# A change to a kernel

A Trainium2 kernel in Tile. Each change is traced through the code before it is run; then its result is given, and at the end why.

## The inputs

From the reference program:

~~~python
D_MODEL = 1024
BATCH = 1
SEQ = 512
DEPTH = 1
CONV_DIM = D_MODEL
CONV_KERNEL = 31
SSM_EXPAND = 2
SSM_DIM = SSM_EXPAND * D_MODEL
SSM_HEAD_DIM = 64
SSM_HEADS = SSM_DIM // SSM_HEAD_DIM
SSM_GROUPS = 4
SSM_STATE = 128
SSM_CONV = 4
SSM_CHUNK = 128
SSM_BC = 2 * SSM_GROUPS * SSM_STATE
FFN_DIM = 2816
FFN_CONV = 3
DN_ALPHA = (2 * DEPTH) ** 0.25
DN_BETA = (8 * DEPTH) ** -0.25
LN_EPS = 1e-5
RMS_EPS = 1e-5
IN_SIZES = (2 * CONV_DIM, SSM_DIM, SSM_DIM + SSM_BC, SSM_HEADS, D_MODEL, D_MODEL)
IN_DIM = sum(IN_SIZES)
DEPTH_2 = 2
N_META = 16
MIX_WIDTH = D_MODEL
ATTN_WIDTH = MIX_WIDTH // 2
CONV_WIDTH = MIX_WIDTH - ATTN_WIDTH
HEAD_DIM = 64
N_Q_HEADS = ATTN_WIDTH // HEAD_DIM
N_KV_HEADS = 2
GROUP = N_Q_HEADS // N_KV_HEADS
KV_WIDTH = N_KV_HEADS * HEAD_DIM
CONV_GROUPS = 8
CONV_K = 3
WINDOW = 128
BLOCK = 128
LEAD_PAD = BLOCK - N_META
ROPE_THETA = 500000.0
ROT_DIM = HEAD_DIM // 4
D_FF = 4 * D_MODEL
IN_WIDTH = ATTN_WIDTH + 2 * KV_WIDTH + 3 * CONV_WIDTH
def setup_inputs(seed=0):
    out = dict(first_inputs(seed))
    for name, value in second_inputs(seed + 1).items():
        if name != "x":
            out[name + "_2"] = value
    return out
def setup_inputs(seed=0):
    import zlib
    import numpy as np
    out = dict(_drawn_inputs(seed))
    spreads = {}
    factors = {'conv_dw_b': 4.177,
     'conv_ln_g': 3.74,
     'conv_ln_b': 7.72,
     'ssm_conv_b': 6.191,
     'ssm_d': 6.994,
     'ssm_norm_w': 3.715,
     'ffn_dw_b': 6.411,
     'sinks_2': 8.0}
    for name, (base, spread) in spreads.items():
        noise = np.random.default_rng([zlib.crc32(name.encode()), seed]).standard_normal(out[name].shape)
        drawn = base * np.exp(spread * noise) if base else spread * noise
        out[name] = __import__('jax').numpy.asarray(drawn.astype(out[name].dtype))
    for name, factor in factors.items():
        out[name] = (out[name] * factor).astype(out[name].dtype)
    return out
~~~

## The kernel

This version passes the check below. Parts that the changes do not touch are left out, as marked.

~~~python
from contextlib import ExitStack
import numpy as np
import concourse.bass as bass
import concourse.tile as tile
from concourse import mybir
from concourse._compat import with_exitstack
F32 = mybir.dt.float32
F32R = mybir.dt.float32r
BF16 = mybir.dt.bfloat16
I32 = mybir.dt.int32
AF = mybir.ActivationFunctionType
ALU = mybir.AluOpType
AX = mybir.AxisListType
PSUM = bass.MemoryType.PSUM
ALPHA = float(2.0 ** 0.25)
SHUF = list(range(8, 16)) + list(range(0, 8)) + list(range(16, 32))
VEC = [
    ("ln_in_g", 0, 8), ("ln_in_b", 0, 8), ("conv_dw_w", 0, 248), ("conv_dw_b", 0, 8),
    ("conv_ln_g", 0, 8), ("conv_ln_b", 0, 8), ("ssm_conv_w", 0, 96), ("ssm_conv_b", 0, 24),
    ("ssm_norm_w", 0, 16), ("ssm_d", 0, 16), ("ssm_dt_bias", 0, 1), ("ssm_a_log", 0, 1),
    ("ln1_g", 0, 8), ("ln1_b", 0, 8), ("ffn_dw_w", 0, 132), ("ffn_dw_b", 0, 44),
    ("ln2_g", 0, 8), ("ln2_b", 0, 8),
# ... lines 23 to 27 left out
VOFF = {}
NV = 0
# ... lines 30 to 32 left out
C_ID, C_ONE = 0, 128
C_COS, C_SIN = 256, 256 + 528
NC32 = 256 + 2 * 528
B_ID, B_SSD, B_ATT, B_SEL = 0, 128, 256, 512
# ... lines 37 to 39 left out
SEGX = [(16, 256, 128, 2), (272, 256, 128, 2)]
CH = 16
NBLK = 8 * 72 + 64 + 128 + 64 + 8 * 44 + 22 * 12 + 2 * (8 * 18 + 64 + 8 * 32 + 32 * 8 + 16 * 4)
NCHUNK = (NBLK + CH - 1) // CH
class Weights:
    def __init__(self, g, src, order):
        self.g, self.src, self.order = g, src, order
        self.raw, self.units, self.held = {}, {}, set()
        self.loaded = self.done = 0
    def hold(self, skip, n):
        u = (len(self.order) + 7) // 8 + skip
        assert u >= self.done, (u, self.done)
        self.held |= set(range(u, u + n))
    def load(self, parts):
        g, c = self.g, self.loaded
        self.loaded += 1
        r = self.raw[c] = g.wraw.tile([128, 2, 8, 128], F32, tag="raw", name="raw")
        src = self.src[c].rearrange("p (u k m) -> p u k m", u=2, k=8)
        n = 2 // parts
        for i in range(0, 2, n):
            g.dma(g.nc.sync, r[:, i:i + n], src[:, i:i + n])
            yield
    def _ahead(self, unit):
# ... lines 63 to 66 left out
        while self.done < min(2 * self.loaded, unit + (HAH if self.done in self.held else AHEAD)):
# ... lines 68 to 71 left out
            else:
                hi = g.whi.tile([128, 8, 128], F32R, tag="whi", name="whi")
                lo = g.wlo.tile([128, 8, 128], F32R, tag="wlo", name="wlo")
# ... lines 75 to 79 left out
    def take(self, desc):
        n = len(self.order)
        assert n < NBLK
        if n % 8 == 0:
            with self.g.tc.high_priority(offset=PRIO if n else P0):
                self._ahead(n // 8)
            self.units.pop(n // 8 - 1, None)
        self.order.append(desc)
        hi, lo = self.units[n // 8]
        return hi[:, n % 8], lo[:, n % 8]
# ... lines 90 to 92 left out
def block_kernel(ctx, tc, xin, meta, wst, wdt, vec, c32, c16, out, order):
# ... lines 94 to 96 left out
    pool = lambda n, b, **k: ctx.enter_context(tc.tile_pool(name=n, bufs=b, **k))
# ... lines 98 to 103 left out
    def A(name, dt=F32R):
        return new(pa, [128, 2, 528], dt, "A", name)
    def F(name, dt=F32):
        tag = FTAG.get(name, "Fe")
        return new(pfs[tag], [128, 528], dt, tag, name)
    turn = {"side": True, "pm": 0, "px": 0}
    def PM(name="pm"):
        turn["pm"] += 1
        z = not turn["side"] and turn["pm"] % 3 == 0
        return new(pz if z else pm, [128, 512], F32, "pz" if z else "pm", name)
    def PX(name="px"):
        turn["px"] += 1
        z = turn["side"] and turn["px"] % 2 == 0
        return new(pz if z else px, [128, 512], F32, "pz" if z else "px", name)
    def S(shape, name, dt=F32):
        return sm.tile(shape, dt, tag=name, name=name)
    DEP = mybir.DependencyInfo(mybir.DependencyClass.NoSync, mybir.DependencyReason.DATA)
    tags, taken, last_in = {}, set(), {}
    def new(pool_, shape, dt, tag, name):
        t = pool_.tile(shape, dt, tag=tag, name=name)
        tags[t.tensor.name] = tag
        return t
    def first(r, o):
        n = o.tensor.name
        if n in tags and n not in taken:
            taken.add(n)
            tag = tags[n]
            if tag in last_in:
                tc.add_manual_dep(r.ins, last_in[tag], DEP, reason="slot order")
            last_in[tag] = r.ins.name
        return r
    def tt(o, a, b, op):
        return first(nc.vector.tensor_tensor(o, a, b, op=op), o)
    def stt(o, a, c, b, op0, op1):
        return first(nc.vector.scalar_tensor_tensor(o, a, c, b, op0=op0, op1=op1), o)
    def ts(o, a, c, d, **k):
        return first(nc.vector.tensor_scalar(o, a, c, d, **k), o)
    def act(o, a, f, **k):
        return first(nc.scalar.activation(o, a, f, **k), o)
    def acopy(o, a):
        return first(nc.scalar.copy(o, a), o)
    def mmul(o, a, b, start, stop):
        r = first(nc.tensor.matmul(o, a, b, start=start, stop=stop), o)
        return r
    def transpose(o, a, i):
        return first(nc.tensor.transpose(o, a, i), o)
    def dma(q, o, a):
        return first(q.dma_start(o, a), o)
    def memset(o, v):
        return first(nc.vector.memset(o, v), o)
    g.dma = dma
    g.tt, g.act_copy, g.A = tt, acopy, A
    tasks = []
    def start(gen, every=0):
        t = [gen, every, every / 2]
        if every:
            tasks.append(t)
        else:
            finish(t)
        return t
    def finish(t):
        for _ in t[0]:
            pass
        if t in tasks:
            tasks.remove(t)
    def tick():
        for t in list(tasks):
            t[2] += 1
            while t[2] >= t[1]:
                t[2] -= t[1]
                if next(t[0], tasks) is tasks:
                    tasks.remove(t)
                    break
    cc = const.tile([128, C_COS], F32, tag="cc", name="cc")
    cb16 = const.tile([128, NC16], BF16, tag="cb16", name="cb16")
    vv = const.tile([128, NV], F32, tag="vv", name="vv")
# ... lines 180 to 192 left out
    ident, ones = (cc[:, o:o + 128] for o in (C_ID, C_ONE))
    identb = cb16[:, B_ID:B_ID + 128]
    mask_ssd = cb16[:, None, B_SSD:B_SSD + 128].to_broadcast([128, 4, 128])
    mask_att = cb16[:, B_ATT:B_ATT + 256]
    sel = cb16[:, B_SEL:B_SEL + 32]
    def V(name, i=0, l=0):
        o = VOFF[name, l] + i
        return vv[:, o:o + 1]
    mhalf = const.tile([128, 4], F32, tag="mhalf", name="mhalf")
    nc.vector.memset(mhalf, -0.5)
    def rsqrt(v, p, n):
        y = S([128, 4], "rs_y")[:p, :n]
        nc.gpsimd.tensor_tensor(y, v, mhalf[:p, :n], op=ALU.pow)
        return y
    def colsum(acc, tk, nt):
        ps = PX("pcs")
        with tc.high_priority(offset=-LATE):
            for j in range(nt):
                mmul(ps[:tk, j:j + 1], acc[:, j * tk:(j + 1) * tk], ones[:, 0:1], start=True,
                     stop=True)
        return ps[:tk, :nt]
    def meansq(acc, tk, nt, width, eps):
        ps = colsum(acc, tk, nt)
        v = S([128, 4], "msv")[:tk, :nt]
        if isinstance(eps, float):
            ts(v, ps, 1.0 / width, eps, op0=ALU.mult, op1=ALU.add)
        else:
            stt(v, ps, 1.0 / width, eps, op0=ALU.mult, op1=ALU.add)
        return v
    def rstd_bcast(acc, tk, nt, width, eps):
        v = meansq(acc, tk, nt, width, eps)
        r = rsqrt(v, tk, nt)
        ps = PX("pbc")
        with tc.high_priority(offset=-LATE2):
            for j in range(nt):
                mmul(ps[:, j * tk:(j + 1) * tk], r[:, j:j + 1].to_broadcast([tk, 128]),
                     ident[:tk, :tk], start=True, stop=True)
        return ps[:, 0:nt * tk]
    def split(dst, src):
        acopy(dst[0], src)
        tt(dst[1], src, dst[0].bitcast(F32), op=ALU.subtract)
    def gemm(acts, name, segs, mt, kt0=0):
        pss = [PM() for _ in segs]
        n = len(acts)
        for k in range(n):
            hi, lo = ws.take((name, kt0 + k, mt))
            for p, (c0, cn) in zip(pss, segs):
                mmul(p[:, :cn], hi, acts[k][:, 0, c0:c0 + cn], start=(k == 0), stop=False)
                mmul(p[:, :cn], hi, acts[k][:, 1, c0:c0 + cn], start=False, stop=False)
            for p, (c0, cn) in zip(pss, segs):
                mmul(p[:, :cn], lo, acts[k][:, 0, c0:c0 + cn], start=False, stop=(k == n - 1))
            tick()
        return [p[:, :cn] for p, (c0, cn) in zip(pss, segs)]
    def gemm_ko(acts, name, ms):
        pss = [PM() for _ in ms]
        for k, x in enumerate(acts):
            for m, p in zip(ms, pss):
                hi, lo = ws.take((name, k, m))
                mmul(p, hi, x[:, 0, 0:512], start=(k == 0), stop=False)
                mmul(p, hi, x[:, 1, 0:512], start=False, stop=False)
                mmul(p, lo, x[:, 0, 0:512], start=False, stop=(k == len(acts) - 1))
        return pss
    def gemm_ab(acts, name, ms, segs, evac, then=None, kt0=0, first=None, again=False, bank=False,
                ko=False):
        n = len(acts)
        blk, pss = {}, {}
        def part(m, si, ks):
            c0, cn = segs[si][:2]
            if bank:
                if m not in pss:
                    pss[m] = PM()
                p = pss[m][:, si * cn:(si + 1) * cn]
            else:
                if (m, si) not in pss:
                    pss[m, si] = PM()
                p = pss[m, si][:, :cn]
            for k in ks:
                if (m, k) not in blk or again:
                    blk[m, k] = ws.take((name, kt0 + k, m))
                hi, lo = blk[m, k]
                mmul(p, hi, acts[k][:, 0, c0:c0 + cn], start=(k == 0), stop=False)
                mmul(p, hi, acts[k][:, 1, c0:c0 + cn], start=False, stop=False)
                mmul(p, lo, acts[k][:, 0, c0:c0 + cn], start=False, stop=(k == n - 1))
                tick()
            if ks[-1] == n - 1:
                evac(m, si, pss[m] if bank else p)
        k0 = {}
        if first is not None:
            for m in ms[:first[0]]:
                part(m, 0, range(first[1]))
                k0[m] = first[1]
            first[2]()
        for si in range(2):
            if ko:
# ... lines 287 to 289 left out
            else:
                for m in ms:
                    part(m, si, range(0 if si else k0.get(m, 0), n))
            if si == 0 and then is not None:
                then()
    class Sum:
        def __init__(self, cn, late=0):
            self.late = late
            self.t, self.cn, self.n, self.prev = F("sum")[:, :cn], cn, 0, None
        def square(self, x):
            self.flush()
            if self.n == 0:
                act(self.t, x, AF.Square)
            else:
                self.prev = F("sq")[:, :self.cn]
                act(self.prev, x, AF.Square)
            self.n += 1
        def flush(self):
            if self.prev is not None:
                with tc.high_priority(offset=-self.late):
                    tt(self.t, self.t, self.prev, op=ALU.add)
                self.prev = None
            return self.t
    ALL = [(0, 512)]
    def layer_norm(tiles, seg, cb, acc=None):
        c0, cn, tk, nt = seg
        sl = slice(c0, c0 + cn)
        if acc is None:
            acc = F("lnacc")[:, :cn]
            tt(acc, tiles[0][:, sl], tiles[1][:, sl], op=ALU.add)
# ... lines 320 to 322 left out
        mu = PX("pmu")[:, :cn]
        mmul(mu, ones, acc, start=True, stop=True)
        sq = Sum(cn)
        for i in range(8):
            x = tiles[i][:, sl]
            stt(x, mu, -1.0 / 1024, x, op0=ALU.mult, op1=ALU.add)
            sq.square(x)
            yield
# ... lines 331 to 337 left out
    def run(gen):
        for _ in gen:
            pass
    hA = [A(f"h{i}") for i in range(8)]
    st = S([128, 4, 2, 6], "bst")
    mv = S([128, 4, 2], "bmv")
    lv = S([128, 4], "lnv")
    lr, nm = S([128, 4], "lnr"), S([128, 4], "lnm")
    zero4 = S([128, 4], "zero4")
    nc.vector.memset(zero4, 0.0)
    for q in range(4):
        with tc.high_priority(offset=STP * (5 - q)):
            for j in range(2):
                nc.vector.bn_stats(st[:, q, j, :], xr[q][:, j * 512:(j + 1) * 512])
            nc.vector.bn_aggr(mv[:, q, :], st[:, q].rearrange("p a b -> p (a b)"))
            o = slice(q, q + 1)
            ts(lv[:, o], mv[:, q, 1:2], 1e-5, None, op0=ALU.add)
            tc.keep_in_program_order(nc.gpsimd.tensor_tensor(lr[:, o], lv[:, o], mhalf[:, 0:1], op=ALU.pow))
            if q < 3:
                nc.gpsimd.tensor_tensor(nm[:, o], mv[:, q, 0:1], lr[:, o], op=ALU.mult)
                nc.gpsimd.tensor_tensor(nm[:, o], zero4[:, o], nm[:, o], op=ALU.subtract)
                act(xr[q], xr[q], AF.Identity, scale=lr[:, o], bias=nm[:, o])
            else:
                x0, x1 = (xr[q][:, j * 512:(j + 1) * 512] for j in range(2))
                ts(x0, x0, mv[:, q, 0:1], lr[:, o], op0=ALU.subtract, op1=ALU.mult)
                ts(x1, x1, mv[:, q, 0:1], lr[:, o], op0=ALU.subtract, op1=ALU.mult)
    xts = []
    for f in range(9):
        if f < 8:
            ps = PX("ptr")
            for q in range(4):
                transpose(ps[:, q * 128:(q + 1) * 128], xr[q][:, f * 128:(f + 1) * 128], ident)
            t = F("xt")[:, 0:512]
            act(t, ps, AF.Identity, scale=V("ln_in_g", f), bias=V("ln_in_b", f))
            xts.append(t)
        if f:
            h_ = hA[f - 1]
            if f % 2:
                first(nc.vector.tensor_copy(h_[:, 0, 0:512], xts[f - 1]), h_)
            else:
                acopy(h_[:, 0, 0:512], xts[f - 1])
            tt(h_[:, 1, 0:512], xts[f - 1], h_[:, 0, 0:512].bitcast(F32), op=ALU.subtract)
    for name, n in (("conv_dw_w", 248), ("conv_ln_g", 8), ("conv_ln_b", 8), ("ssm_conv_w", 96),
                    ("ssm_conv_b", 24), ("ffn_dw_w", 66), ("ffn_dw_b", 22)):
        o = VOFF[name, 0]
        ts(vv[:, o:o + n], vv[:, o:o + n], 0.5, None, op0=ALU.mult)
    vts, cts = {}, {}
    def conv31(i):
        v = vts[i]
        if i % 2 == 0:
            cts["t"] = A(f"c{i}", F32)
        c = cts[i] = cts["t"][:, i % 2, 0:512]
        act(c, v, AF.Identity, scale=V("conv_dw_w", i * 31 + 30), bias=V("conv_dw_b", i))
        with tc.high_priority(offset=-CONV):
            for j in range(29, -1, -1):
                s = 30 - j
                stt(c[:, s:], v[:, :512 - s], V("conv_dw_w", i * 31 + j), c[:, s:],
                    op0=ALU.mult, op1=ALU.add)
    def glu(i):
        if i == 0:
            pa_, pg_ = gemm_ko(hA, "w_in", (0, 8))
        else:
            pa_, = gemm(hA, "w_in", ALL, i)
            pg_, = gemm(hA, "w_in", ALL, 8 + i)
        if i % 2 == 0:
            vts["t"] = A(f"v{i}", F32)
        v = vts["t"][:, i % 2, 0:512]
        act(v, pg_, AF.Tanh, scale=0.5)
        stt(v, v, 1.0, pa_, op0=ALU.add, op1=ALU.mult)
        vts[i] = v
        conv31(i)
    DT = {}
    def time_steps():
        raw = A("wdt", F32).rearrange("p a b -> p (a b)")[:, 0:1024]
        dma(nc.scalar, raw, wdt)
        wh, wl = (A(f"wdt{j}").rearrange("p a b -> p (a b)")[:, 0:1024] for j in range(2))
        split((wh, wl), raw)
        ps = PM("pdt")
        for k in range(8):
            sl = slice(k * 128, (k + 1) * 128)
            mmul(ps, wh[:, sl], hA[k][:, 0, 0:512], start=(k == 0), stop=False)
            mmul(ps, wh[:, sl], hA[k][:, 1, 0:512], start=False, stop=False)
            mmul(ps, wl[:, sl], hA[k][:, 0, 0:512], start=False, stop=(k == 7))
        yield
        w = lambda name: F(name)[:, 0:128]
        x, e, u, s = w("dtx"), w("dte"), w("dtu"), w("dts")
        for c in range(4):
            q = slice(32 * c, 32 * c + 32)
            act(x[q], ps[q, c * 128:(c + 1) * 128], AF.Identity, bias=V("ssm_dt_bias")[q])
        stt(e, x, -1.0, x, op0=ALU.mult, op1=ALU.max)
        act(e, e, AF.Exp, scale=-1.0)
        ts(u, e, 2.0, None, op0=ALU.add)
        nc.vector.reciprocal(u, u)
        tt(s, e, u, op=ALU.mult)
        tt(e, s, s, op=ALU.mult)
        ts(u, e, 1.0 / 17, 1.0 / 15, op0=ALU.mult, op1=ALU.add)
        for n in (13, 11, 9, 7, 5, 3, 1):
            tt(u, u, e, op=ALU.mult)
            ts(u, u, 1.0 / n, None, op0=ALU.add)
        tt(u, u, s, op=ALU.mult)
        ts(x, x, 0.0, None, op0=ALU.max)
        stt(x, u, 2.0, x, op0=ALU.mult, op1=ALU.add)
        ah = S([128, 1], "ahead")
        act(ah, V("ssm_a_log"), AF.Exp)
        ts(s, x, ah, -1.0, op0=ALU.mult, op1=ALU.mult)
        memset(e, 0.0)
        nc.vector.tensor_tensor_scan(u, s, e, 0.0, op0=ALU.add, op1=ALU.add)
        yield
        tok = const.tile([128, 4, 4, 32], F32, tag="tok", name="tok")
        dtT, nacs, dtds, cd = (tok[:, i] for i in range(4))
        pt = PX("pdt2")
        transpose(pt[:, 0:128], x, ident)
        transpose(pt[:, 128:256], u, ident)
        pv = pt[:, 0:256].rearrange("p (i c h) -> p i c h", i=2, c=4)
        first(nc.vector.tensor_copy(dtT, pv[:, 0]), dtT)
        ts(nacs, pv[:, 1], -1.0, None, op0=ALU.mult)
        ahl = F("ahl", BF16)[:, 0:512]
        b16 = F("dtb", BF16)[:, 0:128]
        memset(ahl[96:128], 0.0)
        for p in range(3):
            for c in range(4):
                acopy(ahl[32 * p:32 * p + 32, c * 128:(c + 1) * 128], u[32 * c:32 * c + 32])
            if p < 2:
                acopy(b16, u)
                tt(u, u, b16, op=ALU.subtract)
        yield
        pl = PX("plast")
        mmul(pl[:, 0:128], ident[:, 127:128].to_broadcast([128, 128]), nacs.rearrange("p c h -> p (c h)"), start=True, stop=True)
        plv = pl[:, 0:128].rearrange("p (c h) -> p c h", c=4)
        act(cd, plv, AF.Exp, scale=-1.0)
        tt(dtds, nacs, plv, op=ALU.subtract)
        act(dtds, dtds, AF.Exp)
        tt(dtds, dtT, dtds, op=ALU.mult)
        DT["t"] = ahl, dtT, nacs, dtds, cd
    XG, YN = {}, {}
    def xbc_tile(m, dst):
        ps, = gemm(hA, "w_in", ALL, 32 + m)
        act(dst, ps, AF.Identity, scale=V("ssm_conv_w", m * 4 + 3), bias=V("ssm_conv_b", m))
        for j in (2, 1, 0):
            s = 3 - j
            stt(dst[:, s:], ps[:, :512 - s], V("ssm_conv_w", m * 4 + j), dst[:, s:],
                op0=ALU.mult, op1=ALU.add)
        th = F("th")[:, 0:512]
        act(th, dst, AF.Tanh)
        stt(dst, th, 1.0, dst, op0=ALU.add, op1=ALU.mult)
    def ssd_in(gr):
        bc = A(f"bc{gr}", F32)
        xbc_tile(16 + gr, bc[:, 0, 0:512])
        xbc_tile(20 + gr, bc[:, 1, 0:512])
        xs = [A(f"x{gr}_{j}", F32) for j in range(2)]
        for j in range(4):
            xbc_tile(4 * gr + j, xs[j // 2][:, j % 2, 0:512])
        XG[gr] = (bc, xs)
    def ssd_core(gr):
        ahl, dtT, nacs, dtds, cd = DT["t"]
        bc, xs_ = XG[gr]
        bT, cT = bc[:, 0, 0:512], bc[:, 1, 0:512]
        pcb = PX("pcb")
        for c in range(4):
            sl = slice(c * 128, (c + 1) * 128)
            mmul(pcb[:, sl], bT[:, sl], cT[:, sl], start=True, stop=True)
        cbs = F("cbs")[:, 0:512]
        acopy(cbs, pcb)
        pbt = PX("pbt")
        for c in range(3):
            transpose(pbt[:, c * 128:(c + 1) * 128], bT[:, c * 128:(c + 1) * 128], ident)
        btok = F("btok")[:, 0:384]
        acopy(btok, pbt[:, 0:384])
        pend = []
        def flush():
            while pend:
                pend.pop(0)()
        for hf in range(2):
            X = xs_[hf]
            h0 = 8 * gr + 4 * hf
            xt = A("xt", F32).rearrange("p a b -> p (a b)")[:, 0:1024].rearrange("p (c f) -> p c f", c=4)
            xd = A("xd", F32).rearrange("p a b -> p (a b)")[:, 0:768].rearrange("p (c f) -> p c f", c=3)
            pr = A("pr", F32).rearrange("p a b -> p (a b)")[:, 0:768].rearrange("p (c f) -> p c f", c=3)
            v4 = lambda ap: ap.rearrange("p c (h q) -> p c h q", h=4)
            for cp in range(2):
                pt = PX("ptx")
                for c in range(2):
                    for t in range(2):
                        cs = (2 * cp + c) * 128
                        transpose(pt[:, (2 * c + t) * 128:(2 * c + t + 1) * 128],
                                            X[:, t, cs:cs + 128], ident)
                pv = pt.rearrange("p (c h q) -> p c h q", c=2, h=4)
                bb = lambda a, n: a[:, 2 * cp:2 * cp + n, h0:h0 + 4, None].to_broadcast([128, n, 4, 64])
                tt(v4(xt[:, 2 * cp:2 * cp + 2]), pv, bb(dtT, 2), op=ALU.mult)
                n = 2 if cp == 0 else 1
                tt(v4(xd[:, 2 * cp:2 * cp + n]), pv[:, 0:n], bb(dtds, n), op=ALU.mult)
            yield
            flush()
            for c in range(3):
                ps = PX("pst")[:, 0:256]
                mmul(ps, btok[:, c * 128:(c + 1) * 128], xd[:, c, :], start=True, stop=True)
                if c == 0:
                    acopy(pr[:, 0, :], ps)
                else:
                    pq = pr[:, c, :].rearrange("p (h q) -> p h q", h=4)
                    tt(pq, pr[:, c - 1, :].rearrange("p (h q) -> p h q", h=4),
                       cd[:, c, h0:h0 + 4, None].to_broadcast([128, 4, 64]), op=ALU.mult)
                    tt(pr[:, c, :], pr[:, c, :], ps, op=ALU.add)
            yield
            for t in range(2):
                h = h0 + 2 * t
                pE = PX("pE")[:, 0:384]
                for r in range(2):
                    mmul(pE[64 * r:64 * r + 64], sel[:, h + r:h + r + 1].to_broadcast([128, 64]),
                         ahl[:, 128:512], start=True, stop=True)
                e = F("e")[:, 0:384]
                act(e, pE, AF.Exp)
                po = PX("po")[:, 0:384]
                for c in range(3):
                    mmul(po[:, c * 128:(c + 1) * 128], pr[:, c, 128 * t:128 * t + 128],
                         cT[:, (c + 1) * 128:(c + 2) * 128], start=True, stop=True)
                tt(e, e, po, op=ALU.mult)
                x_ = X[:, t, 0:512]
                d = V("ssm_d", 4 * gr + 2 * hf + t)
                stt(x_[:, 128:512], x_[:, 128:512], d, e, op0=ALU.mult, op1=ALU.add)
                act(x_[:, 0:128], x_[:, 0:128], AF.Copy, scale=d)
                decs = []
                for r in range(2):
                    pA = PX("pA")
                    mmul(pA, sel[:, h + r:h + r + 1].to_broadcast([128, 128]), ahl, start=True,
                         stop=False)
                    mmul(pA, identb, mask_ssd, start=False, stop=True)
                    dec = F("dec")[:, 0:512]
                    for c in range(4):
                        sl = slice(c * 128, (c + 1) * 128)
                        act(dec[:, sl], pA[:, sl], AF.Exp, bias=nacs[:, c, h + r:h + r + 1])
                    if r == 0:
                        flush()
                    tt(dec, dec, cbs, op=ALU.mult)
                    decs.append(dec)
                    if r == 0:
                        yield
                def products(t=t, decs=decs, xt=xt, x_=x_):
                    py = PX("py")
                    for c in range(4):
                        sl = slice(c * 128, (c + 1) * 128)
                        for r in range(2):
                            hc = 64 * (2 * t + r)
                            mmul(py[64 * r:64 * r + 64, sl], xt[:, c, hc:hc + 64], decs[r][:, sl],
                                 start=True, stop=True)
                    tt(x_, x_, py, op=ALU.add)
                pend.append(products)
                yield
        flush()
    def ssd_gate(gr):
        _, xs_ = XG.pop(gr)
        acc = F("zacc")[:, 0:512]
        for j in range(4):
            ps, = gemm(hA, "w_in", ALL, 16 + 4 * gr + j)
            y = xs_[j // 2][:, j % 2, 0:512]
            th = F("zth")[:, 0:512]
            act(th, ps, AF.Tanh, scale=0.5)
            stt(th, th, 1.0, ps, op0=ALU.add, op1=ALU.mult)
            stt(y, th, 0.5, y, op0=ALU.mult, op1=ALU.mult)
            if j == 0:
                act(acc, y, AF.Square)
# ... lines 599 to 603 left out
    def ssd_norm(gr, acc, xs_):
        r = rstd_bcast(acc, 128, 4, 512, 1e-5)
        for j in range(4):
            y = xs_[j // 2][:, j % 2, 0:512]
            stt(y, y, V("ssm_norm_w", 4 * gr + j), r, op0=ALU.mult, op1=ALU.mult)
            yn = A(f"yn{gr}_{j}")
            split((yn[:, 0, 0:512], yn[:, 1, 0:512]), y)
            YN[4 * gr + j] = yn
            yield
    CN = {}
    def conv_norm():
        def cb(i):
            x = cts[i]
            w = F("cw")[:, 0:512]
            act(w, x, AF.Identity, scale=V("conv_ln_g", i), bias=V("conv_ln_b", i))
            act(x, x, AF.Tanh, scale=V("conv_ln_g", i), bias=V("conv_ln_b", i))
            stt(x, x, 1.0, w, op0=ALU.add, op1=ALU.mult)
            CN[i] = A(f"cn{i}")
            split((CN[i][:, 0, 0:512], CN[i][:, 1, 0:512]), x)
            del cts[i]
        yield from layer_norm([cts[i] for i in range(8)], (0, 512, 128, 4), cb)
    gate = {}
    def gate_tile(which, m):
        pg, = gemm(hA, "w_in", ALL, 56 + 8 * which + m)
        if which == 1:
            t = F("gb")[:, 0:512]
        else:
            if m % 2 == 0:
                gate["t"] = A(f"ga{m}", F32)
            t = gate["t"][:, m % 2, 0:512]
        act(t, pg, AF.Tanh, scale=0.5)
        gate[which, m] = t
    part = {}
    def ssm_out(half, m):
        ps, = gemm([YN[8 * half + k] for k in range(8)], "w_ssm_out", ALL, m, kt0=8 * half)
        if half == 0:
            if m % 2 == 0:
                part["t"] = A(f"part{m}", F32)
            part[m] = part["t"][:, m % 2, 0:512]
            acopy(part[m], ps)
        else:
            t = gate.pop((1, m))
            tt(part[m], part[m], ps, op=ALU.add)
            stt(part[m], t, 1.0, part[m], op0=ALU.add, op1=ALU.mult)
    mix = []
    def conv_out(m):
        ps, = gemm([CN[k] for k in range(8)], "w_conv_out", ALL, m)
        t = gate.pop((0, m))
        stt(t, t, 1.0, ps, op0=ALU.add, op1=ALU.mult)
        tt(t, t, part[m], op=ALU.add)
        x = A(f"mix{m}")
        act(x[:, 0, 0:512], t, AF.Copy, scale=0.5)
        stt(x[:, 1, 0:512], t, 0.5, x[:, 0, 0:512].bitcast(F32), op0=ALU.mult, op1=ALU.subtract)
        mix.append(x)
    for i in range(8):
# ... lines 659 to 688 left out
    finish(n)
    turn["side"] = False
    t = start(conv_norm(), EV['cn'])
    for m in range(8):
# ... lines 693 to 699 left out
    RS = {}
    def residual(m, si, ps):
        if m % 2 == 0 and si == 0:
            RS["t"] = A(f"r{m}", F32)
        if si == 0:
            RS[m] = RS["t"][:, m % 2, :]
        c0, cn = SEG512[si][:2]
        r = RS[m][:, 16 + c0:16 + c0 + cn]
        s = hA[m].bitcast(F32)
        stt(r, s[:, 0, c0:c0 + cn], ALPHA, ps, op0=ALU.mult, op1=ALU.add)
        stt(r, s[:, 1, c0:c0 + cn], ALPHA, r, op0=ALU.mult, op1=ALU.add)
        if m == 0:
            RS["acc", si] = F("racc")[:, 0:256]
# ... lines 713 to 716 left out
    def x_seg(si):
        c0, cn, tk, nt = SEG512[si]
        return 16 + c0, cn, tk, nt
    def ln1(si):
        c0, cn, _, _ = SEG512[si]
        def cb(i):
            x = RS[i][:, 16 + c0:16 + c0 + cn]
            hi, lo = hA[i][:, 0, c0:c0 + cn], hA[i][:, 1, c0:c0 + cn]
            act(hi, x, AF.Identity, scale=V("ln1_g", i), bias=V("ln1_b", i))
            ts(x, x, V("ln1_g", i), V("ln1_b", i), op0=ALU.mult, op1=ALU.add)
            tt(lo, x, hi.bitcast(F32), op=ALU.subtract)
        yield from layer_norm([RS[i] for i in range(8)], x_seg(si), cb, RS["acc", si])
    ws.hold(8, 6)
    pend = []
    gemm_ab(mix, "w_o", range(8), SEG512, residual, lambda: pend.append(start(ln1(0), EV['ln1'])))
    pend.append(start(ln1(1)))
    def conv3(dst, ps, m):
        act(dst, ps, AF.Identity, scale=V("ffn_dw_w", m * 3 + 2), bias=V("ffn_dw_b", m))
        for j in (1, 0):
            s = 2 - j
            stt(dst[:, s:], ps[:, :512 - s], V("ffn_dw_w", m * 3 + j), dst[:, s:],
                op0=ALU.mult, op1=ALU.add)
    ff, cgs = [], {}
    def up_evac(m, si, ps):
        if si == 0:
            return
        if m < 22:
# ... lines 744 to 746 left out
            act(th, cg, AF.Tanh)
            stt(cg, th, 1.0, cg, op0=ALU.add, op1=ALU.mult)
        else:
            cv = F("cv")[:, 0:512]
# ... lines 751 to 759 left out
        ps, = gemm(hA, "w_ffn_up", ALL, m)
        up_evac(m, 1, ps)
    def pre_tile(i, nxt, sl, sq):
        gain, l, dst = nxt["gain"], nxt["layer"], nxt["acts"]
        x, hi, lo = h[i][:, sl], dst[i][:, 0, sl], dst[i][:, 1, sl]
        act(hi, x, AF.Copy, scale=V(gain, i, l))
        stt(lo, x, V(gain, i, l), hi.bitcast(F32), op0=ALU.mult, op1=ALU.subtract)
        sq.square(x)
    def pre_scale(sq, si, seg, nxt):
        c0, cn, tk, nt = seg
        sq.flush()
        yield
        if nxt["square"]:
            v = meansq(sq.t, tk, nt, 1024, 1e-6)
            nxt["eps", si] = S([128, 4], "eps")[:tk, :nt]
            stt(nxt["eps", si], v, 1e-6, v, op0=ALU.mult, op1=ALU.mult)
        else:
            acopy(nxt["rb"][:, c0:c0 + cn], rstd_bcast(sq.t, tk, nt, 1024, 1e-6))
# ... lines 778 to 780 left out
        sl = slice(seg[0], seg[0] + seg[1])
        sq = Sum(264, SUML)
        def cb(i):
            act(h[i][:, c0:c0 + cn], h[i][:, c0:c0 + cn], AF.Identity, scale=V("ln2_g", i),
                bias=V("ln2_b", i))
            if si == 0:
                dma(nc.sync, h[i][:, 0:16], meta[:, i * 16:(i + 1) * 16])
            pre_tile(i, pre, sl, sq)
# ... lines 789 to 792 left out
        sl = slice(c0, c0 + cn)
# ... lines 794 to 809 left out
        sl = slice(c0, c0 + cn)
# ... lines 811 to 904 left out
    def operand(gain, layer, square, acts):
        return {"gain": gain, "layer": layer, "square": square, "acts": acts[:8],
                "rb": None if square else F("rb")}
# ... lines 908 to 910 left out
        ps, = gemm(ff, "w_ffn_down", [(16, 512)], m)
        for si in range(2):
            residual(m, si, ps[:, 256 * si:256 * si + 256])
    def begin_ln2():
        h.extend(RS[i] for i in range(8))
        pend.append(start(ln2(0), EV['ln2']))
# ... lines 917 to 920 left out
    for l in range(2):
# ... lines 922 to 930 left out
        def qkv_tile(m):
            if m // 2 not in qkv_pair:
                qkv_pair[m // 2] = A("qkv", F32)
            return qkv_pair[m // 2][:, m % 2, :]
        def proj(dst, p, c0, cn):
            tt(dst[:, c0:c0 + cn], p, rb[:, c0:c0 + cn], op=ALU.mult)
        def rope(x, sl):
            sw = F("rsw")
            first(nc.vector.stream_shuffle(sw[:, sl], x[:, sl], SHUF), sw)
            tt(x[:, sl], x[:, sl], cos[:, sl], op=ALU.mult)
            tt(sw[:, sl], sw[:, sl], sin[:, sl], op=ALU.mult)
            tt(x[:, sl], x[:, sl], sw[:, sl], op=ALU.add)
        KV = {}
        def qkv_done(m):
            x = qkv.pop(m)
            if m == 4:
                rope(x, slice(0, 528))
                K = KV["k"] = A("k")
                split((K[:, 0, :], K[:, 1, :]), x)
            elif m == 5:
                vt = F("vt")[:, 0:512].rearrange("p (b d) -> p b d", b=4)
                vm = const.tile([16, 128], F32, tag="vm", name="vm")
                KV["v"] = vt, vm
                pt = PX("pvt")
                for b in range(4):
                    transpose(pt[:, b * 128:(b + 1) * 128], x[:, 16 + b * 128:144 + b * 128], ident)
                acopy(vt.rearrange("p b d -> p (b d)"), pt)
                pt = PX("pvm")
                transpose(pt[:16, 0:128], x[:, 0:16], ident)
                acopy(vm, pt[:16, 0:128])
            else:
                sl = slice(0 if l == 0 else 16, 528)
                rope(x, sl)
                q = A(f"q{m}")
                split((q[:, 0, sl], q[:, 1, sl]), x[:, sl])
                KV[m] = q
        wait = []
# ... lines 968 to 980 left out
        finish(pend.pop(0))
        gemm_ab(acts, w_in, (4, 5, 0, 1, 2, 3)[:WI], S528, qkv_evac, lambda: finish(pend.pop(0)), ko=KI)
        for m in (0, 1, 2, 3)[WI - 2:]:
            qkv[m] = qkv_tile(m)
# ... lines 985 to 990 left out
        norms = []
        turn["side"] = True
        att = start(attention(l, [KV[i] for i in range(4)], KV["k"], *KV["v"], yP,
                              lambda si: normed(ya, "attn_out_g", l, psegs[si], yn[0:4]), norms), EV['att'])
        cP = [A(f"yc{i}", F32) for i in range(2)]
        yc = [cP[i // 2][:, i % 2, :] for i in range(4)]
        sl = slice(one[0][0], 528)
        ws.hold(12, WO)
        for j in range(4):
# ... lines 1000 to 1004 left out
            y = yc[j]
            act(y, u, AF.Copy, scale=V("conv_w", j * 3 + 2, l))
            for k in (1, 0):
                s = 2 - k
                stt(y[:, s:], u[:, :528 - s], V("conv_w", j * 3 + k, l), y[:, s:],
                    op0=ALU.mult, op1=ALU.add)
            bg = F("cbg")
# ... lines 1012 to 1015 left out
        for t in norms:
            finish(t)
        turn["side"] = False
        oP = [A(f"o{i}", F32) for i in range(4)]
        o = [oP[i // 2][:, i % 2, :] for i in range(8)]
        sums = [Sum(psegs[si][1]) for si in range(2)]
        def out_evac(m, si, ps):
            c0, cn = gsegs[si]
            acopy(o[m][:, c0:c0 + cn], ps)
            sums[si].square(ps)
        pre = operand("mlp_pre_g", l, True, yn)
        ws.hold(8, UP)
        post = lambda si: pend.append(start(post_pre(o, sums, psegs, si, "mix_post_g", l, pre, lambda si: 1e-6),
                                            EV['post'] * (1 - si)))
        gemm_ab(yn, w_out, range(8), gsegs, out_evac, lambda: post(0),
                first=(FO, 4, lambda: [run(normed(yc, "conv_out_g", l, psegs[si], yn[4:8]))
                                     for si in range(2)]))
        post(1)
# ... lines 1034 to 1036 left out
        f = [fP[i // 2][:, i % 2, :] for i in range(8)]
        fsums = None
        for half in range(2):
            r2 = {}
            def up_evac2(m, si, ps, sg=gsegs):
                c0, cn = sg[si]
                if m not in r2:
                    r2[m] = A(f"r2_{m}")
                x = r2[m]
                t = F("relu")[:, :cn]
                act(t, ps, AF.Relu)
                act(x[:, 0, c0:c0 + cn], t, AF.Square)
                tt(t, t, t, op=ALU.mult)
                tt(x[:, 1, c0:c0 + cn], t, x[:, 0, c0:c0 + cn].bitcast(F32), op=ALU.subtract)
            ms = list(range(16 * half, 16 * half + 16))
            if half == 0:
                finish(pend.pop(0))
                gemm_ab(acts, w_up, ms[:UP], gsegs, up_evac2, lambda: finish(pend.pop(0)), ko=KO)
            for m in (ms[UP:] if half == 0 else ms):
                for si, p in enumerate(gemm(acts, w_up, one, m)):
                    up_evac2(m, si, p, one)
            ra = [r2[m] for m in ms]
            def down_evac(m, si, ps, sg=gsegs):
                c0, cn = sg[si]
                fm = f[m][:, c0:c0 + cn]
                if half == 0:
                    acopy(fm, ps)
                else:
                    tt(fm, fm, ps, op=ALU.add)
                    fsums[si].square(fm)
# ... lines 1067 to 1071 left out
            for m in range(4 if half else 8):
                for si, p in enumerate(gemm(ra, w_down, sg, m, kt0=16 * half)):
                    down_evac(m, si, p, sg)
        pre = operand("mix_pre_g", 1, False, ra) if l == 0 else None
        if l == 0:
            ws.hold(16, WI)
        post = lambda si: pend.append(start(post_pre(f, fsums, psegs, si, "mlp_post_g", l, pre,
                                                     lambda si: mlp["eps", si]),
                                            EV['post2'] * (1 - si)))
        gemm_ab(ra, w_down, range(4, 8), gsegs, down_evac, lambda: post(0), kt0=16, again=True)
        post(1)
    while pend:
        finish(pend.pop(0))
    assert len(order) == NBLK, (len(order), NBLK)
WI, UP, WO, FO, FU = 5, 4, 6, 6, 6
KO, KF, KI = 1, 0, 0
PRIO, P0, STP, CONV = 300, 10, 1000, 3000
SUML, LATE, LATE2 = 10, 40, 60
AHEAD, HAH, LAG, LAG2 = 1, 3, 1, 1
DTI = 1
EV = {"dt": 16, "core0": 6, "core1": 3, "core2": 7, "core3": 6, "cn": 4.5, "sn": 10, "att": 9,
      "ln1": 3, "ps": 4, "an": 4, "ln2": 0, "post": 5, "post2": 1.5}
NA, NW = 33, 2
NF = {"Fe": 4, "Fc": 4, "Fs": 6}
FTAG = {n: "Fc" for n in ("sum", "sq", "diag", "racc", "lnacc", "rb", "cw")}
FTAG.update({n: "Fs" for n in ("cbs", "btok", "e", "dec", "p", "pT", "vt", "ahl", "dtb")})
def _constants():
    import ml_dtypes
    c = np.zeros((128, NC32), np.float32)
    c[:, C_ID:C_ID + 128] = np.eye(128)
    c[:, C_ONE:C_ONE + 128] = 1.0
    pos = np.arange(528, dtype=np.float32)
    inv = np.power(np.float32(500000.0), -np.arange(0, 16, 2, dtype=np.float32) / np.float32(16))
    ang = (pos[:, None] * inv[None, :]).astype(np.float32)
    cos, sin = np.cos(ang).T, np.sin(ang).T
    c[:, C_COS:C_COS + 528] = 1.0
    for r in (0, 64):
        c[r:r + 8, C_COS:C_COS + 528] = cos
        c[r + 8:r + 16, C_COS:C_COS + 528] = cos
        c[r:r + 8, C_SIN:C_SIN + 528] = -sin
        c[r + 8:r + 16, C_SIN:C_SIN + 528] = sin
    b = np.zeros((128, NC16), np.float32)
    b[:, B_ID:B_ID + 128] = np.eye(128)
    s = np.arange(128)
    m = np.where(s[:, None] <= s[None, :], 0.0, -1e30)
    b[:, B_SSD:B_SSD + 128] = m
    for p in range(96):
        b[p, B_SEL + p % 32] = 1.0
    j = np.arange(256)
    m = np.where((j[None, :] <= s[:, None] + 128) & (j[None, :] > s[:, None]), 0.0, -1e30)
    b[:, B_ATT:B_ATT + 256] = m
    return c, b.astype(ml_dtypes.bfloat16)
_PERM = np.concatenate([np.r_[64 * i:64 * i + 64, 64 * (4 + i):64 * (4 + i) + 64] for i in range(4)])
def _vectors(inp):
    v = np.zeros((128, NV), np.float32)
    def put(name, l, a):
        v[:, VOFF[name, l]:VOFF[name, l] + a.shape[1]] = a
    cols = lambda a: a.reshape(-1, 128).T
    taps = lambda a: a.reshape(a.shape[0], -1, 128).transpose(2, 1, 0).reshape(128, -1)
    for n in ("ln_in_g", "ln_in_b"):
        put(n, 0, cols(inp[n]))
    for n in ("conv_dw_b", "conv_ln_g", "conv_ln_b", "ssm_conv_b", "ssm_norm_w", "ln1_g", "ln1_b",
              "ffn_dw_b", "ln2_g", "ln2_b"):
        put(n, 0, cols(inp[n][0]))
    for n in ("conv_dw_w", "ssm_conv_w", "ffn_dw_w"):
        put(n, 0, taps(inp[n][0]))
    put("ssm_d", 0, cols(np.repeat(inp["ssm_d"][0], 64)))
    for n in ("ssm_dt_bias", "ssm_a_log"):
        put(n, 0, np.tile(inp[n][0], 4)[:, None])
    for l in range(2):
        for n in ("mix_pre_g", "conv_out_g", "mix_post_g", "mlp_pre_g", "mlp_post_g"):
            put(n, l, cols(inp[n + "_2"][l]))
        put("attn_out_g", l, cols(inp["attn_out_g_2"][l][_PERM]))
        put("conv_w", l, taps(inp["conv_w_2"][l]))
        sk = inp["sinks_2"][l]
        put("sinks", l, np.broadcast_to(sk.reshape(2, 2, 2).transpose(1, 0, 2).reshape(1, 8), (128, 8)))
    return v
def _stream(inp, order):
    mats = {"w_conv_out": inp["w_conv_out"][0], "w_ssm_out": inp["w_ssm_out"][0],
            "w_o": inp["w_o"][0], "w_ffn_up": inp["w_ffn_up"][0], "w_ffn_down": inp["w_ffn_down"][0]}
    w = inp["w_in"][0]
    mats["w_in"] = np.concatenate([w[:, :7168], w[:, 7200:]], axis=1)
    for l in range(2):
        w = inp["w_in_2"][l]
        mats[f"w_in_2_{l}"] = np.concatenate([w[:, _PERM], w[:, 512:]], axis=1)
        w = inp["w_out_2"][l]
        mats[f"w_out_2_{l}"] = np.concatenate([w[_PERM], w[512:]], axis=0)
        mats[f"w_up_2_{l}"] = inp["w_up_2"][l]
        mats[f"w_down_2_{l}"] = inp["w_down_2"][l]
    st = np.zeros((NCHUNK, 128, CH, 128), np.float32)
    for n, (name, k, m) in enumerate(order):
        st[n // CH, :, n % CH, :] = mats[name][k * 128:(k + 1) * 128, m * 128:(m + 1) * 128]
    return st.reshape(NCHUNK, 128, CH * 128)
def _build():
    import concourse.bacc as _bacc
    nc = _bacc.Bacc("TRN2", target_bir_lowering=False, num_devices=1)
    shapes = [("xin", (512, 1024), F32), ("meta", (128, 128), F32), ("wst", (NCHUNK, 128, CH * 128), F32),
              ("wdt", (128, 1024), F32), ("vec", (128, NV), F32), ("c32", (128, NC32), F32),
              ("c16", (128, NC16), BF16)]
    args = [nc.dram_tensor(n, s, d, kind="ExternalInput").ap() for n, s, d in shapes]
    args.append(nc.dram_tensor("out", (8, 128, 512), F32, kind="ExternalOutput").ap())
    order = []
    with tile.TileContext(nc) as tc:
        block_kernel(tc, *args, order)
    return nc, order
def kernel(**inputs):
    from concourse.bass_utils import run_bass_kernel_spmd as _run
    inp = {k: np.asarray(v) for k, v in inputs.items()}
    nc, order = _build()
    c32, c16 = _constants()
    wd = inp["w_in"][0][:, 7168:7200].reshape(8, 128, 32).transpose(1, 0, 2)
    arrays = {
        "xin": np.ascontiguousarray(inp["x"][0]),
        "meta": np.ascontiguousarray(inp["meta_tokens_2"].T.reshape(8, 128, 16).transpose(1, 0, 2).reshape(128, 128)),
        "wst": _stream(inp, order),
        "wdt": np.ascontiguousarray(np.tile(wd, (1, 1, 4)).reshape(128, 1024)),
        "vec": _vectors(inp), "c32": c32, "c16": c16,
    }
    r = _run(nc, [arrays], core_ids=[0])
    o = r.results[0]["out"]
    return np.ascontiguousarray(o.transpose(2, 0, 1).reshape(1, 512, 1024))
~~~

## The check

Each version is built for the chip and then run in the instruction-level simulator with its race detector on. The run must end, and the outputs must be finite and agree with the reference within bounds. A version can fail by a data race, a semaphore race, a deadlock, NaN or inf, wrong values, a read of memory that it has not written, or a refusal by the build. The simulator fills memory that was never written with NaN and refuses most reads of bytes that still belong to an earlier tile. Tile gives a tile its slot at its first write; tiles of one tag take their slots in the order in which the code first writes them, while other ready work may be reordered; a deadlock over slots is found when the kernel is built. The race detector takes semaphore waits and drains, with what follows from them, as order. Queue order serves between TensorE's matmuls and transposes, except in the row-tile case below; on another engine it does not order a compute instruction's write after an earlier compute instruction's read, whatever the distance. It also counts as data races, when nothing orders them, two engines on one PSUM bank and 32-partition quadrant, reads included; two matmuls from different row tiles of one tiling mode into one bank and quadrant; and two Pool instructions in which different Q7 cores both read or both write the same 16 partitions, the cores being counted from each operand's start partition. A wait on an engine's compute instruction covers its earlier compute instructions. Most reads of SBUF or PSUM bytes last written under another tensor's name are refused, padding included.

## Change 1, to the kernel above

~~~diff
--- before.py
+++ after.py
@@ -408,22 +408,20 @@
         conv31(i)
     DT = {}
     def time_steps():
-        raw = A("wdt", F32).rearrange("p a b -> p (a b)")[:, 0:1024]
+        raw = A("wdt", F32)[:, 0, 0:256]
         dma(nc.scalar, raw, wdt)
-        wh, wl = (A(f"wdt{j}").rearrange("p a b -> p (a b)")[:, 0:1024] for j in range(2))
-        split((wh, wl), raw)
-        ps = PM("pdt")
+        ps = PM("pdt")[:, 0:128]
         for k in range(8):
-            sl = slice(k * 128, (k + 1) * 128)
-            mmul(ps, wh[:, sl], hA[k][:, 0, 0:512], start=(k == 0), stop=False)
-            mmul(ps, wh[:, sl], hA[k][:, 1, 0:512], start=False, stop=False)
-            mmul(ps, wl[:, sl], hA[k][:, 0, 0:512], start=False, stop=(k == 7))
+            sl = slice(k * 32, (k + 1) * 32)
+            for j in range(2):
+                for c in range(4):
+                    mmul(ps[32 * c:32 * c + 32], raw[:, sl],
+                         hA[k][:, j, c * 128:(c + 1) * 128].bitcast(F32),
+                         start=(k == 0 and j == 0), stop=(k == 7 and j == 1))
         yield
         w = lambda name: F(name)[:, 0:128]
         x, e, u, s = w("dtx"), w("dte"), w("dtu"), w("dts")
-        for c in range(4):
-            q = slice(32 * c, 32 * c + 32)
-            act(x[q], ps[q, c * 128:(c + 1) * 128], AF.Identity, bias=V("ssm_dt_bias")[q])
+        act(x, ps, AF.Identity, bias=V("ssm_dt_bias"))
         stt(e, x, -1.0, x, op0=ALU.mult, op1=ALU.max)
         act(e, e, AF.Exp, scale=-1.0)
         ts(u, e, 2.0, None, op0=ALU.add)
@@ -497,7 +495,8 @@
             sl = slice(c * 128, (c + 1) * 128)
             mmul(pcb[:, sl], bT[:, sl], cT[:, sl], start=True, stop=True)
         cbs = F("cbs")[:, 0:512]
-        acopy(cbs, pcb)
+        v3 = lambda t: t.rearrange("p (c s) -> p c s", c=4)
+        tt(v3(cbs), v3(pcb), mask_ssd, op=ALU.mult)
         pbt = PX("pbt")
         for c in range(3):
             transpose(pbt[:, c * 128:(c + 1) * 128], bT[:, c * 128:(c + 1) * 128], ident)
@@ -560,15 +559,14 @@
                 for r in range(2):
                     pA = PX("pA")
                     mmul(pA, sel[:, h + r:h + r + 1].to_broadcast([128, 128]), ahl, start=True,
-                         stop=False)
-                    mmul(pA, identb, mask_ssd, start=False, stop=True)
+                         stop=True)
                     dec = F("dec")[:, 0:512]
                     for c in range(4):
                         sl = slice(c * 128, (c + 1) * 128)
                         act(dec[:, sl], pA[:, sl], AF.Exp, bias=nacs[:, c, h + r:h + r + 1])
                     if r == 0:
                         flush()
-                    tt(dec, dec, cbs, op=ALU.mult)
+                    stt(dec, dec, 1.0, cbs, op0=ALU.min, op1=ALU.mult)
                     decs.append(dec)
                     if r == 0:
                         yield
@@ -1113,7 +1111,7 @@
     b = np.zeros((128, NC16), np.float32)
     b[:, B_ID:B_ID + 128] = np.eye(128)
     s = np.arange(128)
-    m = np.where(s[:, None] <= s[None, :], 0.0, -1e30)
+    m = np.where(s[:, None] <= s[None, :], 1.0, 0.0)
     b[:, B_SSD:B_SSD + 128] = m
     for p in range(96):
         b[p, B_SEL + p % 32] = 1.0
@@ -1166,7 +1164,7 @@
     import concourse.bacc as _bacc
     nc = _bacc.Bacc("TRN2", target_bir_lowering=False, num_devices=1)
     shapes = [("xin", (512, 1024), F32), ("meta", (128, 128), F32), ("wst", (NCHUNK, 128, CH * 128), F32),
-              ("wdt", (128, 1024), F32), ("vec", (128, NV), F32), ("c32", (128, NC32), F32),
+              ("wdt", (128, 256), F32), ("vec", (128, NV), F32), ("c32", (128, NC32), F32),
               ("c16", (128, NC16), BF16)]
     args = [nc.dram_tensor(n, s, d, kind="ExternalInput").ap() for n, s, d in shapes]
     args.append(nc.dram_tensor("out", (8, 128, 512), F32, kind="ExternalOutput").ap())
@@ -1184,7 +1182,7 @@
         "xin": np.ascontiguousarray(inp["x"][0]),
         "meta": np.ascontiguousarray(inp["meta_tokens_2"].T.reshape(8, 128, 16).transpose(1, 0, 2).reshape(128, 128)),
         "wst": _stream(inp, order),
-        "wdt": np.ascontiguousarray(np.tile(wd, (1, 1, 4)).reshape(128, 1024)),
+        "wdt": np.ascontiguousarray(wd.reshape(128, 256)),
         "vec": _vectors(inp), "c32": c32, "c16": c16,
     }
     r = _run(nc, [arrays], core_ids=[0])
~~~

### Trace

1. The diff, hunk by hunk.
 - `time_steps`: `raw` shrinks to 256 columns of one tag "A" tile. `wh` and `wl` (two "A" tiles) and their `split` go. One PSUM tile `pdt` is written in four 32-partition blocks, and one `act` fills `x`.
 - `ssd_core`, first part: `cbs` (tag "Fs") is written by a VectorE multiply of `pcb` with `mask_ssd` instead of a ScalarE copy.
 - `ssd_core`, second part: the mask matmul into `pA` goes, and `dec` is clamped at 1.0 and multiplied by `cbs` in one `stt`.
 - `_constants`: the SSD mask becomes 1/0 instead of 0/-1e30.
 - `_build` and `kernel`: `wdt` becomes (128, 256), without the fourfold tiling.

2. Shapes of the projection. The host gives `wd` as (128, 8, 32), flattened so that column k*32+h holds row k*128+p of head h. The kernel slices `raw[:, k*32:(k+1)*32]`: 0:32 at k=0, 128:160 at k=4, 224:256 at k=7. The DMA fills `[:, 0, 0:256]`, so every read column is written under this tile's name. `A` passes through `new`, and `dma` calls `first` on a slice with the same tensor name, so slot order is still recorded.

3. Does the result land where `x` expects it? Before, `x[32c:32c+32]` took chunk c's 128 columns from a replicated row block. Now block c of `ps` has stationary [128, 32] and moving `hA[k][:, j, c*128:(c+1)*128]`, so partition 32c+h, column s is head h at token c*128+s. The layout is identical. `ssm_dt_bias` is tiled four times on the host, so the full 128-partition bias serves all blocks.

4. Is the arithmetic complete? hi and lo of `hA` (j=0, 1) are both multiplied by the unsplit float32 weight. The old form dropped lo·lo; the new one drops nothing. `bitcast(F32)` on an `hA` slice stands elsewhere too (`h_[:, 0, 0:512].bitcast(F32)`), and both operands are float32, so dtypes agree. One instruction outputs 128 columns, inside one bank.

5. Can the four groups spoil one another's written bits? They are open together in one bank. At k=0, j=0 the matmul for c=0 has start=True on partitions 0-31, then c=1 on 32-63, c=2 on 64-95, c=3 on 96-127. The Trainium skill, on PSUM, says that such a start clears the bank only on the quadrants the output writes, and that groups in different quadrants of a bank are independent. M=32 fills exactly one quadrant. So k=0, j=1 adds onto c's own sum, k=4 adds, and k=7, j=1 ends each group after 16 terms. Stale bits never matter, because each quadrant has its own start.

6. Is the column position legal? The Trainium skill, on TensorE, allows output starts at 0/32/64/96, each selecting a column tile. All operands span K=128 from partition 0, so there is one row tile, and the row-tile collision does not arise. TensorE queue order covers the writes. The ScalarE read `act(x, ps, ...)` depends on all four blocks of the same tile, and Tile puts the wait. All 128 × 128 values it reads have been written.

7. Slots. "A" loses two tiles and gains none. `raw` now lives until the last projection matmul, which needs only `raw`, `hA` and the `pdt` bank. None of them depends on a later "A" tile, so no cycle follows. The "pm"/"pz" turn is unchanged: one `PM` call before and after.

8. `cbs`. `tt(v3(cbs), v3(pcb), mask_ssd, ...)`: all three views are [128, 4, 128]. `mask_ssd` is bfloat16 with a zero-step dimension, in SBUF; `pcb` is the only PSUM input; the output is float32 in SBUF. VectorE mixes float32 and bfloat16 already in `tt(u, u, b16, ...)`, which matches the engine's float32 internal conversion. `pcb` has all four 128-column blocks written before. `first` still sees the `cbs` tensor name on its first write.

9. Orientation. `pcb` is B^T C, so rows are source s and columns target t within a chunk. The old mask came in through an identity, so it too had s on partitions: 0 where s <= t. The new mask is 1 at s <= t and 0 elsewhere on the same axes. The product keeps the same triangle.

10. `pA` now has one matmul, with start=True and stop=True over 512 columns: `sel` picks the three bfloat16 pieces of head h+r, rows 96-127 of `ahl` being zeroed by `memset(ahl[96:128], 0.0)`. It is a complete group; no read waited on the removed matmul alone. `identb` and the mask columns are still loaded.

11. Does the clamp alter kept values? `s` is -dt·exp(a_log), never positive beyond rounding, and `u` is its running sum. For s <= t the exponent `acs[t] - acs[s]` is at most zero up to rounding, so min with 1.0 changes only a last-digit excess on the diagonal.

12. What of s > t? There the exponent is positive and no longer masked, so `Exp` may grow by up to the decay summed over a chunk, and can overflow past about 88. The sizes of `ssm_a_log` and the time steps are not printed. If +inf appears in `dec`, `stt(dec, dec, 1.0, cbs, op0=ALU.min, op1=ALU.mult)` turns it into 1.0 before the multiply by a zero of `cbs`: 1·0 = 0, not inf·0. No NaN can arise, and `products` reads `dec` after that instruction. What remains open is whether an inf held briefly in SBUF is itself counted; the check as worded demands finite outputs, though its E class names "on the way".

13. Engine order of the clamp: four `act` writes on ScalarE, then an in-place VectorE `stt` on the same tile, which Tile orders. Both SBUF inputs start at partition 0, so the quadrant hazard is absent. For r=0 `flush()` still stands between them, as before.

14. Weighing. Layout, written bits, masks and slots all hold. The riskiest new access is the unmasked `Exp` into `dec`, closed for the outputs by the `ALU.min` in the `stt`. Second is the interleaving of four open groups in one bank, closed by the per-quadrant starts. The forecast is a pass, with a transient inf as the main doubt.

Verdict before the run: it passes the check (chance of passing: 75 in 100).

### Result

The version produced NaN or inf.

~~~text
NonfiniteError: dt.float32@pA_1554_set:[[512, 128], [1, 128]]_acted has 1412 nonfinite elements, 8.6181640625%
~~~

## Trying a fix

Step 12. The message's `[[512, 128], [1, 128]]` is one 128-column slice of `pA`; 1412 of 16384 results of its `Exp` are nonfinite (8.618 %). The clamp in `stt` comes after that `act`. The repair must bound the exponent, `nacs` included, before `Exp`, keeping the 1/0 mask.

~~~diff
--- before.py
+++ after.py
@@ -564,8 +564,10 @@
                     for c in range(4):
                         sl = slice(c * 128, (c + 1) * 128)
-                        act(dec[:, sl], pA[:, sl], AF.Exp, bias=nacs[:, c, h + r:h + r + 1])
+                        ts(dec[:, sl], pA[:, sl], nacs[:, c, h + r:h + r + 1], 0.0, op0=ALU.add,
+                           op1=ALU.min)
+                    act(dec, dec, AF.Exp)
                     if r == 0:
                         flush()
-                    stt(dec, dec, 1.0, cbs, op0=ALU.min, op1=ALU.mult)
+                    tt(dec, dec, cbs, op=ALU.mult)
                     decs.append(dec)
                     if r == 0:
~~~

Every exponent reaching `Exp` is now at most 0, so no result can overflow; entries with s > t become at most about 1 and meet a zero of `cbs`. Kept entries are unchanged up to rounding. The first write of `dec` moves to VectorE, with four `ts` and one `act` per head. Tile and PSUM counts stay the same, so a slot deadlock is unlikely. A fault later in the kernel, hidden by this stop, is the remaining doubt. Chance of passing: 88 in 100.

The patched version passed the check.

The run confirms that with the exponent bounded before `Exp` the kernel passes; the patched version was not run on a chip. The patch cures the overflow and keeps the 1/0 mask and the removal of the mask matmul. It moves the change's `ALU.min` ahead of `Exp`. It gives up the bias add inside `act`, which four VectorE `ts` now do, and the one `Exp` waits for all four. The other printed `Exp` calls in `ssd_core` and `time_steps` need no such bound.

## Why change 1 failed

The deciding rule is the check's "NaN or inf", listed as a failure of its own. The message shows it applied to the result of the `Exp`, and not only to outputs.

In the kernel before change 1, `mmul(pA, identb, mask_ssd, start=False, stop=True)` added -1e30 at s > t before `Exp`, so the positive exponents there never reached it.

By the code a chip would likely be unharmed: `ALU.min` with 1.0, then a zero in `cbs`, gives 0. How VectorE's min treats infinity was not run.

The trace in hindsight. Step 12 reached the place and the arithmetic. Its "No NaN can arise" may well hold, but it left the inf, which decided, as "What remains open". Step 14 called the unmasked `Exp` "closed for the outputs by the `ALU.min`", which assumes that only values reaching outputs count. The "E class" and its "on the way", which step 12 cites, do not stand in the check as printed.

The old mask value showed what had kept the exponent down, and the running sum over a 128-token chunk showed that it could climb far. The drawn sizes of `ssm_a_log` and the time steps are not printed, so overflow could be judged possible but not certain; 75 for a pass was too high.

Steps 3, 5 and 11, recounted, hold: the same layout of `x`, 16 terms in each of four separate quadrant groups, and exponents at s <= t that are not positive beyond rounding. The patched version keeps all three.

To carry over. When a causal mask moves from before an `Exp` to after it, bound the exponent on the masked side unless it is known to stay too small to overflow: a later clamp may save the product, yet an infinity written by the `Exp` still fails a check that counts intermediates.
